# A change to a kernel

A Trainium2 kernel in Tile. Each change is traced through the code before it is run; then its result is given, and at the end why.

## The inputs

From the reference program:

~~~python
D_MODEL = 1024
BATCH = 1
SEQ = 256
DEPTH = 1
GRID_W = 64
N_MEM = 256
EPS = 1e-6
ATT_HEADS = 8
ATT_KV_HEADS = 2
ATT_HEAD_DIM = 64
ATT_WIDTH = ATT_HEADS * ATT_HEAD_DIM
KV_WIDTH = ATT_KV_HEADS * ATT_HEAD_DIM
ROPE_THETA = 10000.0
Q_BLOCK = 128
SGU_GROUPS = 4
SGU_WIDTH = 512
SGU_GROUP_CH = SGU_WIDTH // SGU_GROUPS
SGU_CHUNK = 128
IN_COLS = ATT_WIDTH + 2 * KV_WIDTH + 2 * SGU_WIDTH + 2 * D_MODEL
X_HEADS = 4
X_HEAD_DIM = 128
X_WIDTH = X_HEADS * X_HEAD_DIM
N_GROUPS = 4
EXPERTS_PER_GROUP = 4
N_EXPERTS = N_GROUPS * EXPERTS_PER_GROUP
TOP_K = 2
D_EXPERT = 512
DEPTH_2 = 2
N_MIXERS = 4
HEADS_PER_GROUP = 4
GROUP_WIDTH = D_MODEL // N_MIXERS
HD = GROUP_WIDTH // HEADS_PER_GROUP
MIX_WIDTH = N_MIXERS * GROUP_WIDTH
NSA_HEADS = HEADS_PER_GROUP
NSA_CMP_LEN = 32
NSA_CMP_STRIDE = 16
NSA_CMP_HIDDEN = 4 * HD
NSA_SEL_LEN = 64
NSA_TOPK = 16
NSA_WINDOW = 512
DIFF_HEADS = HEADS_PER_GROUP
DIFF_QK_DIM = HD // 2
DIFF_V_DIM = HD
GLA_HEADS = HEADS_PER_GROUP
HG_DK = HD
def setup_inputs(seed=0):
    out = dict(first_inputs(seed))
    for name, value in second_inputs(seed + 1).items():
        if name != "x":
            out[name + "_2"] = value
    return out
def setup_inputs(seed=0):
    import zlib
    import numpy as np
    out = dict(_drawn_inputs(seed))
    spreads = {}
    factors = {'nsa_qk_gain_2': 3.591,
     'diff_qk_gain_2': 3.562,
     'gla_norm_2': 2.947,
     'hgrn_norm_2': 3.634,
     'ple_norm_2': 19.249,
     'diff_lambda_2': 2.776,
     'diff_norm_2': 4.055}
    for name, (base, spread) in spreads.items():
        noise = np.random.default_rng([zlib.crc32(name.encode()), seed]).standard_normal(out[name].shape)
        drawn = base * np.exp(spread * noise) if base else spread * noise
        out[name] = __import__('jax').numpy.asarray(drawn.astype(out[name].dtype))
    for name, factor in factors.items():
        out[name] = (out[name] * factor).astype(out[name].dtype)
    return out
~~~

## The kernel

This version passes the check below. Parts that the changes do not touch are left out, as marked.

~~~python
import math
from contextlib import ExitStack, contextmanager
from functools import partial
from types import SimpleNamespace
import numpy as np
import concourse.bass as bass
import concourse.tile as tile
from concourse import mybir
from concourse._compat import with_exitstack
F32 = mybir.dt.float32
F32R = mybir.dt.float32r
BF16 = mybir.dt.bfloat16
# ... lines 13 to 30 left out
def _constants():
# ... lines 32 to 42 left out
    c["ahead"] = np.broadcast_to(np.where(np.arange(8) == 0, f(1000), f(0)), (128, 8))
# ... lines 44 to 87 left out
_ORDER2 = (
    "si di0 di1 gi nr sn ga dn s0 qk lq su l s1 s2 l64 c0 l32 dv l16 s3 d0 lv0 d1 d2 og0 c1 l8 l4 lv1 l2 og1 "
    "c2 l1 d3 l128 do c3 l0 m0 m1 lo m2 a0 e0 m3 a1 a2 b0 e1 b1 a3 e2 b2 e3 b3")
_TURN = (("u", 0), ("h", 1), ("v", 0), ("s", 2), ("d", 1))
MIX1 = dict(t8=3, t4=5, g8=2, e4=4, early=("rows", "qk", "sq", "w_sT", "v", "k_z", "g8", "e4", "tmp2"))
MIX2 = dict(t8=3, g3=3, g2=2, f4=2, qn=1, early=("at", "g3", "ld", "zg", "zh", "gqt", "gkt", "gb", "k2", "vsw", "nk_t", "nq_t", "hid", "cbl", "hv", "sm"))
_QPERM = np.concatenate([np.arange(h * 64, h * 64 + 64) for p in range(4) for h in (p, p + 4)])
def _layout(i):
# ... lines 96 to 118 left out
    gu = np.stack([i["w_gate"][0], i["w_up"][0]], 1).reshape(16, 2, 2, 4, 128, 512)
    a["w_gu1"] = gu.transpose(0, 1, 2, 4, 3, 5)
# ... lines 121 to 147 left out
    gu = np.stack([i["moe_w_gate_2"][0], i["moe_w_up_2"][0]], 1).reshape(8, 2, 2, 4, 128, 7, 512)
    a["w_gu2"] = gu.transpose(0, 5, 1, 2, 4, 3, 6)
# ... lines 150 to 162 left out
    def tile(self, shape, dt, name, tag=None, **k):
        return (self.first if (tag or name) in self.early else self.rest).tile(shape, dt, name=name, tag=tag or name, **k)
class _Prog:
    def __init__(self, ctx, tc, io, dump):
# ... lines 167 to 170 left out
        self.base = pool("raw", 4)
        self.raws = [self.base] * 4
        self.hls = self.hl = [pool("hl", 4)] * 4
        self.turn_of = self.turn_hl = 0
        self.ahead, self.once = [], []
        self.rs_ins = None
        self.sp = None
# ... lines 178 to 182 left out
        self.psD, self.psL = _Banks(pairs[0]), _Banks(pairs[1])
        self.psG = _Banks(ones[0], pairs[2], ones[1], pairs[2])
        self.psS, self.psO = _Banks(pairs[2], pairs[2], ones[0]), _Banks(ones[1])
        self.consts = self.cp.tile([128, _CW], F32, name="consts")
        self.ident = self.c("ident")
        self.x = self.cp.tile([128, 2, D], F32, name="xres")
# ... lines 189 to 194 stand in the diff
        nc.vector.memset(self.neghalf, -0.5)
        self.still = self.cp.tile([128, 128], BF16, name="still")
        nc.vector.memset(self.still, 0.0)
        self.mm_ins = None
        self.w_r = [self.cp.tile([128, 8, n], F32, name=f"w_r{n}") for n in (20, 8)]
        self.b_r = self.cp.tile([128, 20], F32, name="b_r")
        self.junk = self.cp.tile([128, D], BF16, name="junk")
    @contextmanager
    def phase(self, name, hl, raw=0, early=(), whole=False, **counts):
        self.counts = counts
        with ExitStack() as ctx:
            pool = lambda n, bufs: ctx.enter_context(self.tc.tile_pool(name=name + n, bufs=bufs))
            first, dead = self.raws, early and pool("_e", 2)
            if raw:
                self.raws = [pool("_r", raw)] * raw + first
            if whole:
                self.raws = self.raws + self.hls
            if hl:
                self.hl = self.hls + [pool("_w", hl)] * hl
            self.sp = _Tiles(early, dead, pool("", 2))
            self.turn_of = self.turn_hl = 0
            yield
            self.raws, self.hl = first, self.hls
        self.sp = None
# ... lines 219 to 224 left out
    def t8(self, name, dt=F32):
        return self.sp.tile([128, 2048], dt, name=name, tag="t8", bufs=self.counts["t8"])
# ... lines 227 to 229 left out
        return self.sp.tile(shape, dt, name=name, tag=tag, bufs=self.counts[tag])
    def bank(self, pool, name):
        return pool.take(name)
    def load(self, ap, cols=2048):
        if self.ahead:
            return self.ahead.pop(0)
        if self.turn_of == len(self.raws) and self.once:
            w = self.once.pop(0)
            self.nc.sync.dma_start(w[:, :cols], ap)
            return w
        w = self.raws[self.turn_of % len(self.raws)].tile([128, 2048], F32, name="raw")
# ... lines 241 to 254 left out
    def load_ahead(self, *aps):
        for ap in aps:
            w = self.base.tile([128, 2048], F32, name="raw")
            self.nc.sync.dma_start(w[:, :ap.shape[1]], ap)
            self.ahead.append(w)
    def split(self, src):
        nc = self.nc
        pool = self.hl[self.turn_hl % len(self.hl)]
        self.turn_hl += 1
        n = src.shape[1]
        wh = pool.tile([128, 1024], F32R, name="wh")[:, :n]
        wl = pool.tile([128, 1024], F32R, name="wl")[:, :n]
        hi = nc.scalar.copy(wh, src)
# ... lines 268 to 283 stand in the diff
                continue
            self.tc.add_manual_dep(i.ins, to.ins.name, mybir.DependencyInfo(
                mybir.DependencyClass.NoSync, mybir.DependencyReason.DATA), reason="issue order")
    def mm3(self, out, lhs, rhs, first, last):
        nc = self.nc
        nc.tensor.matmul(out, lhs[0], rhs[1], start=first, stop=False)
        nc.tensor.matmul(out, lhs[1], rhs[0], start=False, stop=False)
        self.mm_ins = nc.tensor.matmul(out, lhs[0], rhs[0], start=False, stop=last)
    def warm(self, n):
        ps = self.bank(self.psC, "ps_w")
        for _ in range(n):
            ins = self.nc.tensor.matmul(ps, self.still, self.still[:, None, :].to_broadcast([128, 4, 128]), start=True, stop=True)
            self.behind((ins,), (self.mm_ins,))
# ... lines 297 to 302 left out
    def rsqrt(self, dst, src, mul, add, n, pool=False):
# ... lines 304 to 317 left out
    def zero(self, t, to=0.0):
        self.behind((self.nc.gpsimd.memset(t, to),), (self.rs_ins,))
    def squares(self, c, n, ts=(0, 1)):
        w = D // n
        for t in ts:
            ins = self.nc.scalar.activation(self.junk[:, :w], self.x[:, t, c * w:(c + 1) * w], AF.Square,
                                            accum_out=self.ss[:, t, c:c + 1])
        self.ss_n = n
        return ins
# ... lines 327 to 330 left out
    def scale_by(self, x, rs):
        nc = self.nc
        xs = self.t8("xs").rearrange("p (t d) -> p t d", t=2)
# ... lines 334 to 338 left out
    def sum_x(self):
        if not self.ss_n:
            for c in range(4):
                self.squares(c, 4)
# ... lines 343 to 356 left out
    def split_evac(self, hi, lo, src, scale=None):
        nc = self.nc
        if scale is None:
            return nc.scalar.copy(hi, src), nc.vector.tensor_tensor(lo, src, hi.bitcast(F32), op=ALU.subtract)
        return (nc.scalar.activation(hi, src, AF.Identity, scale=scale),
                nc.vector.scalar_tensor_tensor(lo, src, scale, hi.bitcast(F32), op0=ALU.mult, op1=ALU.subtract))
    def transposed(self, xs, gain, pool=None, tag="t8"):
        nc = self.nc
        hi, lo = (self.tn(tag, "xt" + n, [128, 8, 256], F32R) for n in "hl")
        pool = pool or self.psA
        for k2 in range(4):
# ... lines 368 to 372 left out
            for k in range(2):
                kk = 2 * k2 + k
                ins = self.split_evac(hi[:, kk], lo[:, kk], ps[:, k], gain[:, kk:kk + 1])
        self.gates, self.tr_ins = [()] * 2 + [ins] * 8, ins
        return hi, lo
    def part_out(self, w, ps, xt, k0, n, g, first, last):
        nc = self.nc
        for t in range(2):
            for k in range(n):
                self.mm3(ps[:, t], [a[:, k0 + k, t * 128:(t + 1) * 128] for a in xt],
                         [a[:, k * 256:(k + 1) * 256] for a in w], first and k + t == 0, last and t == 1 and k + 1 == n)
        if last:
            xs = self.x[:, :, g * 256:(g + 1) * 256]
            nc.vector.tensor_tensor(xs, xs, ps, op=ALU.add)
            self.squares(g, 4)
    def turned(self, src, name, pool):
        ps = self.bank(pool, name).rearrange("p (c t) -> p c t", c=2)
# ... lines 390 to 393 left out
    def attend(self, sc):
# ... lines 395 to 404 left out
        ps = self.turned(lambda c, t: pr[:, t, c * 128:(c + 1) * 128], "ps_p", self.psS)
        p_t = self.sp.tile([128, 2, 256], F32, name="p_t", bufs=4)
        nc.scalar.copy(p_t, ps)
        return p_t
    def mixer1(self):
# ... lines 410 to 425 left out
        def mem_norm():
            mem = self.t8("mem").rearrange("p (t d) -> p t d", t=2)
# ... lines 428 to 432 left out
        def cross_k(g):
            if g == 0:
                v.ck_t = self.t4("ck_t", [128, 4, 256])
            nc.scalar.copy(v.ck_t[:, 2 * g:2 * g + 2], cols_of(v.mt, io["w_ckv"][g], "ps_ck"))
        def cross_v(g):
            if g == 0:
                v.cv = self.t4("cv", [128, 2, 512])
            nc.scalar.copy(v.cv[:, :, g * 256:(g + 1) * 256], rows_of(v.mt, io["w_ckv"][2 + g], "ps_cv"))
# ... lines 441 to 456 left out
        def qkv(g):
# ... lines 458 to 460 left out
            if g < 2:
                nc.scalar.copy(v.qk[:, :, g * 256:(g + 1) * 256], ps)
            else:
                nc.scalar.copy(v.qk[:, :, 512:640], ps[:, :, :128])
                nc.scalar.copy(v.v, ps[:, :, 128:])
# ... lines 466 to 489 left out
        def rotate():
            qk = v.qk
            ssq = self.sp.tile([128, 2, 10], F32, name="ssq")
            for t in range(2):
                sq = self.sp.tile([128, 10, 64], F32, name="sq", bufs=1)
                nc.scalar.activation(sq.rearrange("p h d -> p (h d)"), qk[:, t], AF.Square)
                nc.vector.tensor_reduce(ssq[:, t], sq, axis=AX.X, op=ALU.add)
# ... lines 497 to 500 left out
            for t in range(2):
                sq = self.sp.tile([128, 10, 64], F32, name="sq", bufs=1)
                for n, h0, h1 in (("q", 0, 8), ("k", 8, 10)):
                    ct, st = v.tab[n]
                    sh = [128, h1 - h0, 32]
                    for e in range(2):
                        nc.gpsimd.tensor_tensor(sq[:, h0:h1, e::2], qk4[:, t, h0:h1, 1 - e::2],
# ... lines 508 to 510 left out
                nc.vector.tensor_tensor(qk4[:, t], qk4[:, t], sq, op=ALU.add)
# ... lines 512 to 524 left out
        def head(h):
# ... lines 526 to 533 left out
            if h == 1:
                v.ot = [self.t4("o" + a, [128, 4, 256], F32R) for a in "hl"]
# ... lines 536 to 540 left out
            self.split_evac(v.ot[0][:, p], v.ot[1][:, p], o)
        def unit_mix(g2):
            if g2 == 0:
                v.st = [self.tn("e4", "s" + a, [128, 4, 256], F32R) for a in "hl"]
# ... lines 545 to 558 left out
            self.split_evac(v.st[0][:, sl], v.st[1][:, sl], tmp)
        def gate(g):
            if g == 0:
                v.gates = [self.tn("g8", "gates", [128, 2048]).rearrange("p (m a t) -> p m a t", m=4, a=2) for _ in range(2)]
            nc.scalar.activation(v.gates[g % 4 // 2][:, 2 * (g % 2):2 * (g % 2) + 2, g // 4], cols_of(v.xt, w_in[7 + g], "ps_g"),
                                 AF.Tanh, scale=0.5)
        def merge(mm):
            g, m = divmod(mm, 4)
            if mm == 0:
                v.mg = [self.t8("mg" + a, F32R).rearrange("p (k t) -> p k t", k=8) for a in "hl"]
# ... lines 569 to 574 left out
            nc.vector.scalar_tensor_tensor(tmp, v.gates[g][:, m], 1.0, ps, op0=ALU.add, op1=ALU.mult)
            nc.vector.tensor_tensor(tmp[:, 0], tmp[:, 0], tmp[:, 1], op=ALU.add)
            nc.scalar.activation(v.mg[0][:, mm], tmp[:, 0], AF.Copy, scale=0.5)
            nc.vector.scalar_tensor_tensor(v.mg[1][:, mm], tmp[:, 0], 0.5, v.mg[0][:, mm].bitcast(F32),
                                           op0=ALU.mult, op1=ALU.subtract)
        def out(g, i):
            if i == 0:
# ... lines 582 to 584 left out
                v.out.append((w, self.bank(self.psA, "ps_r").rearrange("p (t c) -> p t c", t=2)))
# ... lines 586 to 590 left out
        def cross_q(g):
            if g == 0:
                v.q_t = self.t4("q_t", [128, 4, 256])
                v.ot = [self.t4("o" + a, [128, 4, 256], F32R) for a in "hl"]
            nc.scalar.mul(v.q_t[:, 2 * g:2 * g + 2], cols_of(v.xt, io["w_cq"][g], "ps_cq"), 128 ** -0.5)
        def cross_head(h):
# ... lines 597 to 603 left out
            self.split_evac(v.ot[0][:, h], v.ot[1][:, h], o)
        def cross_out(i):
# ... lines 606 to 608 left out
            for g in range(2):
                w = self.split(v.wc[g][:, i * 1024:(i + 1) * 1024])
                for t in range(2):
# ... lines 612 to 614 left out
                    if i == 1:
                        xs = self.x[:, t, g * 512:(g + 1) * 512]
                        nc.vector.tensor_tensor(xs, xs, v.pc[g][t], op=ALU.add)
                        self.squares(g, 2, (t,))
# ... lines 619 to 643 left out
    def logits(self, gain, wr, n, xt):
# ... lines 645 to 647 left out
        for k2 in range(4):
            ps = self.turned(lambda c, t: self.x[:, t, (2 * k2 + c) * 128:(2 * k2 + c + 1) * 128], "ps_tr", self.psA)
            self.xt_ins = (
                nc.scalar.activation(xt[:, 2 * k2], ps[:, 0], AF.Identity, scale=gain[:, 2 * k2:2 * k2 + 1]),
                nc.vector.tensor_scalar(xt[:, 2 * k2 + 1], ps[:, 1], gain[:, 2 * k2 + 1:2 * k2 + 2], None, op0=ALU.mult))
# ... lines 653 to 658 left out
    def fill(self, n=1):
        for _ in range(n):
            if self.side:
                self.side.pop(0)()
# ... lines 663 to 695 left out
        ps = self.bank(self.psC, "ps_rk")[:, :2 * n].rearrange("p (t n) -> p t n", t=2)
        before = self.c("before").bitcast(BF16)
# ... lines 698 to 703 left out
    def split_rows(self, rs):
# ... lines 705 to 707 left out
        for t in range(2):
            for c in range(2):
                sl = slice(c * 512, (c + 1) * 512)
                hi = nc.scalar.activation(h[:, t, sl], self.x[:, t, sl], AF.Copy, scale=rs[:, t:t + 1])
                if t + c == 0:
                    self.behind((hi,), self.xt_ins)
        def low(t, c, last=None):
            sl = slice(c * 512, (c + 1) * 512)
            ins = nc.vector.scalar_tensor_tensor(l[:, t, sl], self.x[:, t, sl], rs[:, t:t + 1], h[:, t, sl].bitcast(F32),
                                                 op0=ALU.mult, op1=ALU.subtract)
            self.behind((ins,), (last,))
            return ins
        return (h, l), low, hi
    def gate_splits(self, rows, low, ev):
        self.last_ev = ev[7]
        self.gates = [(rows, low), (rows, ev[0][1]), (rows, ev[2][1]), (ev[1][0], ev[4][1]), (ev[4][0], ev[6][1]), ev[7]]
    def tokens_of(self, mask, n):
        ps = self.bank(self.psC, "ps_ct")[:, :n]
        for t in range(2):
            self.nc.tensor.matmul(ps, self.c("before").bitcast(BF16)[:, 128:], mask[:, t], start=t == 0, stop=t == 1)
# ... lines 728 to 735 left out
    def overflow(self, flag, parts, gain, comb, past, n, nf, gu, down):
        nc, tc = self.nc, self.tc
        over = self.small("over", 2, n)
        nc.vector.scalar_tensor_tensor(over, past[0], past[1], comb, op0=ALU.is_gt, op1=ALU.mult)
        some = nc.values_load(flag[0:1, 0:1])
        raws, self.raws, ahead, self.ahead = self.raws, [r for r in self.raws if r not in (self.base, self.hls[0])], self.ahead, []
        with tc.If(some > 0):
            idr = self.sp.tile([128, 128], F32R, name="idr", bufs=1)
            nc.vector.tensor_copy(idr, self.ident)
            xt = self.t8("xo").rearrange("p (k t) -> p k t", k=8)
            for k in range(8):
# ... lines 747 to 751 left out
                nc.scalar.activation(xt[:, k], ps, AF.Identity, scale=gain[:, k:k + 1])
# ... lines 753 to 755 left out
            with tc.For_i(0, n, 1) as e:
# ... lines 757 to 759 left out
                for f in range(nf):
                    acc = []
                    for a, pool in ((0, self.psB), (1, self.psC)):
                        self.turn_of = 0
                        w = [self.load(gu(e, f, a, c)).rearrange("p (k c) -> p k c", k=4) for c in range(2)]
# ... lines 765 to 769 left out
                        acc.append(pss)
                    ht = self.t8("hto")[:, :1024].rearrange("p (k t) -> p k t", k=4)
                    for m in range(2):
                        sl = slice(2 * m, 2 * m + 2)
                        nc.scalar.activation(ht[:, sl], acc[0][m], AF.Silu)
                        nc.vector.tensor_tensor(ht[:, sl], ht[:, sl], acc[1][m], op=ALU.mult)
                    for c in range(2):
                        w = self.load(down(e, f, c))
                        for q, k, h, r in self.down_parts(w, nf, c):
                            for t in range(2):
                                nc.tensor.matmul(y[2 * t + h], ht[:, k, t * 128:(t + 1) * 128], r,
                                                 start=f == 0 and k == 0, stop=f == nf - 1 and k == 3)
                for t in range(2):
                    for c in range(2):
                        xo = self.x[:, t, c * 512:(c + 1) * 512]
                        nc.vector.scalar_tensor_tensor(xo, y[2 * t + c], oc[:, t:t + 1], xo, op0=ALU.mult, op1=ALU.add)
            for c in range(2):
                self.squares(c, 2)
        self.raws, self.ahead = raws, ahead
# ... lines 789 to 792 left out
    def moe1(self):
        nc, io = self.nc, self.io
        gain = self.gcols[:, 3]
        rs = self.rstd_x()
        self.once = [self.t8("x_t")]
        ps = self.logits(gain, self.w_r[0], 20, self.once[0])
# ... lines 799 to 810 left out
        for t in range(2):
            ins = nc.vector.scalar_tensor_tensor(groups(mask)[:, t], r[:, t, 1:], 1.5, selb[:, t], op0=ALU.is_lt, op1=ALU.mult)
        low(1, 0, ins)
# ... lines 814 to 821 left out
        comb = self.small("comb", 2, 16)
        nc.vector.tensor_tensor(groups(comb), w4[:, :, None, :].to_broadcast(sh), groups(mask), op=ALU.mult)
        self.dump("comb", comb)
        y = [self.bank(self.psA, "ps_y") for _ in range(4)]
        st = {}
        def places(g):
# ... lines 828 to 832 left out
            st["xe", g] = self.t8("xe").rearrange("p (k e s) -> p k e s", k=8, e=4)
        def gather(g, k):
            oh, xe = st["oh", g], st["xe", g]
# ... lines 836 to 838 left out
            if k % 2:
                nc.vector.tensor_scalar(xe[:, k], ps, gain[:, k:k + 1], None, op0=ALU.mult)
            else:
                nc.scalar.activation(xe[:, k], ps, AF.Identity, scale=gain[:, k:k + 1])
        def turn(j):
# ... lines 844 to 847 left out
            for t in range(2):
                nc.tensor.matmul(ps[:, 256:258], oh[:, t], comb[:, t, 2 * j:2 * j + 2], start=t == 0, stop=t == 1)
# ... lines 850 to 856 left out
        def products(ps, xs, aps, first=True, last=True):
# ... lines 858 to 862 left out
        def up(j, a):
            xe = st["xe", j // 2]
# ... lines 865 to 874 left out
        def hidden(j):
# ... lines 876 to 878 left out
            ht = self.sp.tile([128, 4, 128], F32, name="ht")
            nc.scalar.copy(ht.rearrange("p f s -> p (f s)"), pt)
            st["ht", j] = ht
        def down(j):
            ht = st["ht", j]
# ... lines 884 to 957 left out
    def head_rstd(self, name, x, d, pool=True):
# ... lines 959 to 961 left out
        for t in range(2):
            sq = self.sp.tile([128, 512], F32, name="hsq", tag="pr", bufs=3)
# ... lines 964 to 968 left out
    def mixer2(self, l):
# ... lines 970 to 1053 left out
        def diff(h):
# ... lines 1055 to 1061 left out
            nc.scalar.copy(v.od[:, h // 2], self.pair_out((v.pd, pt), (vs, vs)))
        def narrow():
            w = self.weights(io[f"w_sm_{l}"], 8)
            ps = self.bank(self.psD, "ps_sm").rearrange("p (m t) -> p m t", m=2)
# ... lines 1066 to 1069 left out
            for j in range(2):
                nc.vector.tensor_copy(v.k2[:64, j], ps[64 * j:64 * j + 64, 0])
                nc.scalar.copy(v.k2[64:, j, :255], ps[64 * j:64 * j + 64, 0, 1:])
            v.sm = self.sp.tile([28, 256], F32, name="sm", bufs=1)
            nc.vector.tensor_copy(v.sm, ps[:28, 1])
        def gate_in():
            v.zz = self.tn("g3", "zz", [128, 2, 384])
            nc.scalar.copy(v.zz[:, :, :256], rows_of(0, "ps_rf"))
        def gates():
# ... lines 1079 to 1086 left out
            nc.scalar.activation(v.ng, ps2[:, :64].rearrange("p (t c) -> p t c", t=2)[:, :, 16:28], AF.Tanh, scale=0.5)
# ... lines 1088 to 1091 left out
            nc.scalar.activation(kh, zz[:, :, :256], AF.Tanh, scale=0.5)
            v.lg = lg = self.tn("g3", "lg", [128, 2, 384])
            ab = self.tn("g3", "ab", [128, 2, 384])
            lo = 256 * l
            nc.scalar.activation(ab[:, :, lo:], zz[:, :, lo:], AF.Abs)
            nc.scalar.activation(ab[:, :, lo:], ab[:, :, lo:], AF.Exp, scale=-1.0)
# ... lines 1098 to 1120 left out
            nc.scalar.activation(ab[:, :, lo:], ab[:, :, lo:], AF.Ln, bias=1.0)
            nc.vector.scalar_tensor_tensor(lg[:, :, lo:], zz[:, :, lo:], 0.0, ab[:, :, lo:], op0=ALU.min, op1=ALU.subtract)
            nc.vector.tensor_scalar(lg[:, :, 256:], lg[:, :, 256:], 1.0 / 16, None, op0=ALU.mult)
            self.dump(f"lg{l}", lg)
        def linear_qk():
# ... lines 1126 to 1128 left out
            nc.scalar.copy(v.kt[:, 2], ps[:, 1])
        def linear_q():
            nc.scalar.copy(v.qt[:, :2], cols_of(2, "ps_rq"))
        def sums():
# ... lines 1133 to 1137 left out
            nc.scalar.copy(v.kt[:, :2], ps)
            for c0, c1 in ((0, 2), (2, 3)):
# ... lines 1140 to 1144 left out
                nc.scalar.copy(b[:, c0:c1], ps[:, :c1 - c0])
            v.level = self.linear_attention(v.qt, v.kt, b)
        def linear_v(g):
            if g == 0:
                v.vv = self.tn("f4", "vv", [128, 2, 512])
            nc.scalar.copy(v.vv[:, :, g * 256:(g + 1) * 256], rows_of(8 + g, "ps_vv"))
# ... lines 1151 to 1154 left out
        def out_gate(g):
# ... lines 1156 to 1161 left out
            nc.scalar.activation(og, ps, AF.Tanh, scale=0.5)
# ... lines 1163 to 1179 left out
        def to_mix(c2):
            if not hasattr(v, "mix"):
                v.mix = [self.t8("mix", F32R).rearrange("p (k t) -> p k t", k=8) for _ in range(2)]
            if c2 == 0:
                ps = o_s
            elif c2 == 1:
# ... lines 1186 to 1189 left out
            self.split_evac(v.mix[0][:, sl], v.mix[1][:, sl], ps)
        def out(g, m):
            if g not in v.out:
                w = self.load(io[f"w_out2_{l}"][g].rearrange("p k c -> p (k c)"))
                bank = self.bank((self.psD, self.psD, self.psO, self.psL)[g], "ps_r").rearrange("p (t c) -> p t c", t=2)
# ... lines 1195 to 1200 left out
        steps = dict(si=sparse_in, sn=sparse_norm, dn=diff_norm, dv=diff_v, nr=narrow, gi=gate_in, ga=gates, qk=linear_qk,
                     lq=linear_q, su=sums, do=diff_out, lo=linear_out)
# ... lines 1203 to 1215 left out
    def linear_attention(self, qt, kt, b):
# ... lines 1217 to 1219 left out
        for _ in range(2):
# ... lines 1221 to 1226 left out
            zs.append((zg, zh))
            xk.append(x)
# ... lines 1229 to 1256 left out
        def level(lv, vv=None, out=None):
# ... lines 1258 to 1265 left out
            if lv == 0:
                for c in range(2):
# ... lines 1268 to 1273 left out
                    nc.scalar.copy(out[:, 2 * c:2 * c + 2], ps)
# ... lines 1275 to 1287 left out
            nc.scalar.activation(blk(d)[:, :, :lv], blk(d)[:, :, :lv], AF.Exp, scale=-1.0)
            nc.vector.tensor_tensor(blk(x)[:, :, :lv], blk(kt)[:, :, :lv], blk(d)[:, :, :lv], op=ALU.mult)
            fill_z(z, d, lv)
            if lv == 128:
                ps = self.bank(self.psL, "ps_lg").rearrange("p (h t) -> p h t", h=4)
                nc.tensor.matmul(ps, x[:, 2, :128], z[0].rearrange("p h i t -> p h (i t)"), start=True, stop=True)
                nc.scalar.copy(at[:, :4, 1], ps)
# ... lines 1295 to 1298 left out
                nc.scalar.copy(at[:, 4:, 1], ps)
# ... lines 1300 to 1303 left out
            for i in range(2):
                ps = scores(x, z, i).rearrange("p h (n s) -> p h n s", s=lv)
                if lv >= 32:
                    for n in range(64 // lv):
                        r = slice(2 * n * lv, 2 * n * lv + lv)
                        nc.scalar.copy(at[r, :, 2 * i, (2 * n + 1) * lv:(2 * n + 2) * lv], ps[r, :, n])
# ... lines 1310 to 1313 left out
    def compressed(self, l, k2, pos, cw2, gc, q_t, ng, out):
        nc, io = self.nc, self.io
        ps = self.bank(self.psD, "ps_ch").rearrange("p (j c) -> p j c", j=2)
# ... lines 1317 to 1329 left out
        nc.scalar.copy(hid, ps)
# ... lines 1331 to 1333 left out
        ps = self.bank(self.psD, "ps_cht")[:, :128].rearrange("p (j c n) -> p j c n", j=2, c=2)
# ... lines 1335 to 1339 left out
        nc.scalar.activation(th, ps[:, :, :, :15], AF.Tanh, scale=0.5)
# ... lines 1341 to 1345 left out
        ps = self.bank(self.psD, "ps_cc")
# ... lines 1347 to 1352 left out
        for h in range(4):
            nc.scalar.copy(vc[32 * h:32 * h + 32, h], ps[32 * h:32 * h + 32, 64:128])
# ... lines 1355 to 1363 left out
        ps = self.bank(self.psD, "ps_kct")
        nc.tensor.transpose(ps[:, :15], kc.rearrange("p a d -> p (a d)"), self.ident[:15, :15])
        for a in range(2):
            r = slice(64 * a, 64 * a + 64)
            nc.scalar.activation(kct[r, a, :15], ps[r, :15], AF.Identity, scale=gc[r, 3:4])
# ... lines 1369 to 1371 left out
        ps = self.bank(self.psD, "ps_cs")[:, :128].rearrange("p (t h n) -> p t h n", t=2, h=4)
# ... lines 1373 to 1390 left out
        ps = self.bank(self.psD, "ps_pc")
# ... lines 1392 to 1394 left out
        nc.scalar.copy(pct, ps[:, :256])
        ps = self.bank(self.psD, "ps_co").rearrange("p (c t) -> p c t", c=2)
        for c in range(2):
            nc.tensor.matmul(ps[:, c], vc[:, 2 * c:2 * c + 2].rearrange("p h d -> p (h d)"), pct, start=True, stop=True)
        nc.vector.tensor_tensor(out, out, ps, op=ALU.add)
# ... lines 1400 to 1408 left out
    def sparse_head(self, q_t, k_t, ng, h):
# ... lines 1410 to 1416 left out
        for t in range(2):
# ... lines 1418 to 1425 left out
            prs.append(pr)
# ... lines 1427 to 1432 left out
        for br in range(2):
# ... lines 1434 to 1436 left out
            nc.scalar.copy(pts[:, br], ps[:, :3])
        return pts
    def diff_head(self, l, q_t, k_t, lam):
# ... lines 1440 to 1445 left out
        self.behind((nc.vector.tensor_tensor(lm, l4[:, :, 0], l4[:, :, 1], op=ALU.mult),), self.tr_ins[1:])
# ... lines 1447 to 1450 left out
        def head(h):
# ... lines 1452 to 1454 left out
            for c in range(2):
# ... lines 1456 to 1469 left out
                prs.append(pr)
# ... lines 1471 to 1473 left out
            for c in range(2):
# ... lines 1475 to 1480 left out
                nc.scalar.copy(pts[:, c], ps[:, :3])
            return pts
        return head
    def ple_rows(self, l):
# ... lines 1485 to 1489 left out
        for t in range(2):
            for c in range(2):
# ... lines 1492 to 1495 left out
                nc.scalar.copy(pp[:, t, c * 512:(c + 1) * 512], ps)
        return pp
    def ple(self, l, pp=None):
# ... lines 1499 to 1504 left out
        for g in range(4):
# ... lines 1506 to 1511 left out
            nc.scalar.activation(th, ps, AF.Tanh, scale=0.5)
            nc.vector.scalar_tensor_tensor(th, th, 1.0, pp[:, :, sl], op0=ALU.add, op1=ALU.mult)
            nc.vector.scalar_tensor_tensor(self.x[:, :, sl], th, 0.5, self.x[:, :, sl], op0=ALU.mult, op1=ALU.add)
            if l == 0:
                self.squares(g, 4)
# ... lines 1517 to 1519 left out
    def ffn(self):
# ... lines 1521 to 1525 left out
        for j in range(14):
# ... lines 1527 to 1529 left out
            hl = self.sp.tile([128, 2, 256], F32R, name="ffl")
            for m in range(2):
# ... lines 1532 to 1535 left out
                nc.scalar.activation(sg, ps[:, 0], AF.Silu)
                nc.vector.tensor_tensor(sg, sg, ps[:, 1], op=ALU.mult)
                nc.scalar.copy(hh[:, m], sg)
                nc.vector.tensor_tensor(hl[:, m], sg, hh[:, m].bitcast(F32), op=ALU.subtract)
            wd = self.weights(io["w_fd"][j], 2)
            for k in range(2):
                for t in range(2):
                    for c in range(2):
                        self.mm3(y[2 * t + c], [a[:, k, t * 128:(t + 1) * 128] for a in (hh, hl)],
                                 wd(k, c * 512, (c + 1) * 512), j + k == 0, j == 13 and k == 1)
        for t in range(2):
            for c in range(2):
                xs = self.x[:, t, c * 512:(c + 1) * 512]
                nc.vector.tensor_tensor(xs, xs, y[2 * t + c], op=ALU.add)
                self.squares(c, 2, (t,))
        self.dump("h0b", self.x)
        return pp
    def moe2(self):
        nc, io = self.nc, self.io
        gain = self.gcols[:, 8]
        rs = self.rstd_x()
        self.once = [self.t8("once"), self.t8("x_t")]
        ps = self.logits(gain, self.w_r[1], 8, self.once[1])
# ... lines 1559 to 1563 left out
        ins = nc.vector.tensor_scalar(mask, self.before(lg), 1.5, None, op0=ALU.is_lt)
        low(1, 0, ins)
        rk = self.ranks(mask, 8)
        comb = self.top2(lg, 8, mask)
        st = {}
        def order():
            cnt = self.tokens_of(mask, 8)
            place, c8 = self.c("place"), self.small("cnt8", 8)
            nc.vector.tensor_tensor(c8, cnt, self.c("ahead"), op=ALU.add)
# ... lines 1573 to 1581 left out
            for n, a in (("rk_o", rk), ("comb_o", comb)):
# ... lines 1583 to 1594 left out
        def load_order():
            _, e = nc.values_load_multi_w_load_instructions(st["idx"][0:1, :], engines=(mybir.EngineType.SP,), min_val=0, max_val=7)
# ... lines 1597 to 1602 left out
        def places(g):
# ... lines 1604 to 1606 left out
            ins = nc.vector.tensor_tensor(oh, self.c("slots")[:, None, None, :w].to_broadcast([128, 2, n, w]),
                                          r[:, :, p:p + n, None].to_broadcast([128, 2, n, w]), op=ALU.is_equal)
            if g != "f":
                self.behind((ins,), self.last_ev[1:])
            st["oh", g] = oh
            if g == "p":
                st["xe", 6] = self.sp.tile([128, 8, 128], F32, name="xp", bufs=1)
                return ins
            for i in range(n):
                st["oh", p + i] = oh[:, :, i]
                xe = self.t8("xe", F32R)
                st["xe", p + i] = [xe[:, h * 1024:(h + 1) * 1024].rearrange("p (k s) -> p k s", k=8) for h in range(2)]
            return ins
        def gather(g, k):
            p, n, w = groups[g]
            oh = st["oh", g].rearrange("p t e s -> p t (e s)")
            ps = self.bank(self.psG if g == "f" else self.psC, "ps_ga")[:, :n * w]
            for i, (t, h) in enumerate((t, h) for t in range(2) for h in range(2)):
# ... lines 1625 to 1636 stand in the diff
                nc.tensor.transpose(ps[:, t * 128:(t + 1) * 128], st["oh", p][:, t].bitcast(F32), self.ident)
            oht = self.sp.tile([128, 256], F32R, name="oht", bufs=1)
            nc.scalar.copy(oht, ps[:, :256])
            st["oht", p] = oht
        def turn_narrow():
            oh = st["oh", "p"].rearrange("p t e s -> p t (e s)").bitcast(F32)
# ... lines 1643 to 1645 left out
            for t in range(2):
                nc.tensor.matmul(ps[:, 256:258], oh[:, t], st["comb_o"][:, t, 6:8], start=t == 0, stop=t == 1)
            oht = self.sp.tile([128, 256], F32R, name="ohtn", bufs=1)
            cw = self.small("cw", 1)
            nc.scalar.copy(oht, ps[:, :256])
            for b in range(2):
                r = slice(64 * b, 64 * b + 64)
                nc.scalar.copy(cw[r], ps[r, 256 + b:257 + b])
            st["oht", 6] = oht, cw
        def products(out, xs, kt, aps, first, last):
            ws = [self.load(ap.rearrange("p k c -> p (k c)")) for ap in aps]
            n = 4 // kt
            for k in range(kt):
                for i in range(n):
                    for b in range(2):
                        sl = slice(64 * b, 64 * b + 64)
                        ins = nc.tensor.matmul(out[i][sl], xs(k, sl), ws[b][:, (n * k + i) * 512:(n * k + i + 1) * 512],
                                               start=first and k == 0, stop=last and k == kt - 1)
                        self.behind((ins,), (self.mm_ins,))
                        self.mm_ins = ins
        def narrow(f, part):
            both = range(2)
            if part < 2:
                ps = self.bank(self.psD, "ps_gn")
                for c in both:
                    products([ps], lambda k, sl: st["xe", 6][:, 4 * c + k, sl], 4,
# ... lines 1672 to 1681 stand in the diff
            for c in both:
                products(st["yd", 6], lambda k, sl: st["htn"][:, 2 * c + k, sl], 2,
                         [of("w_d2", 6 + b, f, c) for b in both], f + c == 0, f == 6 and c == 1)
            if f == 6:
# ... lines 1686 to 1693 stand in the diff
                ins = nc.tensor.transpose(ps[:, k * 128:(k + 1) * 128], h[:, k * 128:(k + 1) * 128], self.ident)
                self.behind((ins,), (self.mm_ins,))
            return ps
# ... lines 1697 to 1723 stand in the diff
            if f == 0:
                st["yd", p] = [self.bank(self.psB, "ps_yd") for _ in range(2)]
            yd, ht = st["yd", p], st["ht", n]
            for c in range(2):
                w = self.weights(of("w_d2", p, f, c), 2)
                for k in range(2):
                    for i in range(2):
                        self.mm3(yd[i], [x[:, 2 * c + k] for x in ht], w(k, i * 512, (i + 1) * 512),
                                 f + c + k == 0, f == 6 and c + k == 2)
            if f == 6:
                finish(p, yd)
        def finish(p, yd, scale=None):
# ... lines 1736 to 1742 stand in the diff
            ps = self.bank(self.psC, "ps_sc")
            oht = st["oht", p][0] if p == 6 else st["oht", p]
            for i in range(2):
                ins = nc.tensor.matmul(ps, oht[:, t * 128:(t + 1) * 128], st["o", p][c][i], start=i == 0, stop=i == 1)
# ... lines 1747 to 1759 stand in the diff
        at = {(0, 3): "a", (2, 3): "b", (4, 3): "c"}
        for n in range(43):
            if n == 1:
                load_order()
                places("p")
                self.side += [partial(gather, "p", k) for k in range(8)]
            if n < 42:
                p, f = divmod(n, 7)
                if f == 2:
                    self.side.append(partial(turn, p))
                if n == 5:
                    self.side.append(turn_narrow)
                if (p, f) in at:
                    self.fill(99)
                    g = at[p, f]
                    places(g)
# ... lines 1776 to 1788 stand in the diff
                      lambda e, f, a, c: io["w_gu2"][bass.ds(e, 1), f, a, c].rearrange("o p k c -> (o p) (k c)"),
                      lambda e, f, c: io["w_d2"][bass.ds(e, 1), f, c].rearrange("o p k c -> (o p) (k c)"))
        self.dump("h1b", self.x)
@with_exitstack
def tile_two_blocks(ctx, tc, io, out, dump=None, start=None):
    p = _Prog(ctx, tc, io, dump)
    p.out = out
    def block1():
        with p.phase("mix1", 1, **MIX1):
            p.mixer1()
        with p.phase("moe1", 0, raw=6, whole=True, t8=3):
            p.moe1()
    def layer0():
        with p.phase("mix2_0", 0, **MIX2):
            p.first_norm = not start
            p.mixer2(0)
        with p.phase("ffn", 4, t8=3):
            p.ple(0, p.ffn())
# ... lines 1807 to 1813 stand in the diff
    if start and start != "block1":
        p.load_consts()
        p.load_x()
    for f in (block1, layer0, layer1):
        if not start or f.__name__ == start:
            f()
    if start and start != "layer1":
# ... lines 1821 to 1835 left out
~~~

## The check

Each version is built for the chip and then run in the instruction-level simulator with its race detector on. The run must end, and the outputs must be finite and agree with the reference within bounds. A version can fail by a data race, a semaphore race, a deadlock, NaN or inf, wrong values, a read of memory that it has not written, or a refusal by the build. The simulator fills memory that was never written with NaN and refuses most reads of bytes that still belong to an earlier tile. Tile gives a tile its slot at its first write; tiles of one tag take their slots in the order in which the code first writes them, while other ready work may be reordered; a deadlock over slots is found when the kernel is built.

## Change 1, to the kernel above

~~~diff
--- before.py
+++ after.py
@@ -189,6 +189,7 @@
         self.ss = self.cp.tile([128, 2, 4], F32, name="ss_x")
         self.ss_n, self.gates = 0, []
         self.side = []
+        self.late, self.last_split = [], None
         self.first_norm = False
         self.gcols = self.cp.tile([128, 10, 8], F32, name="gcols")
         self.neghalf = self.cp.tile([128, 32], F32, name="neghalf")
@@ -268,16 +269,28 @@
         lo = nc.vector.tensor_tensor(wl, src, wh.bitcast(F32), op=ALU.subtract)
         if self.gates:
             self.behind((hi, lo), self.gates.pop(0))
+        self.last_split = hi, lo
         return wh, wl
     def weights(self, ap, kt):
         cols = ap.shape[2]
         w = self.load(ap.rearrange("p k c -> p (k c)"), kt * cols)
         n = kt // 2 * cols
         tiles = [self.split(w[:, i * n:(i + 1) * n]) for i in range(2)]
+        self.run_late()
         def at(k, c0=0, c1=cols):
             o = k % (kt // 2) * cols
             return [t[:, o + c0:o + c1] for t in tiles[k // (kt // 2)]]
         return at
+    def later(self, chunks, do):
+        self.late.append([chunks, do])
+    def run_late(self, whole=False):
+        due, self.late = self.late, []
+        for n, do in due:
+            if whole or n <= 1:
+                for ins in do():
+                    self.behind((ins,), (self.last_split[0 if ins.ins.engine == mybir.EngineType.Activation else 1],))
+            else:
+                self.late.append([n - 1, do])
     def behind(self, ins, last):
         for i, to in zip(ins, last):
             if not to:
@@ -1625,12 +1638,17 @@
                 ins = nc.tensor.matmul(ps, parts[h][:, t, k * 128:(k + 1) * 128], oh[:, t], start=i == 0, stop=i == 3)
                 if g != "f":
                     self.behind((ins,), (self.mm_ins,))
-            if g == "p":
-                return nc.scalar.activation(st["xe", 6][:, k], ps, AF.Identity, scale=gain[:, k:k + 1])
-            for i in range(n):
-                xe = st["xe", p + i]
-                ins = self.split_evac(xe[0][:, k], xe[1][:, k], ps[:, i * 128:(i + 1) * 128], gain[:, k:k + 1])
-            return ins
+            def empty():
+                if g == "p":
+                    return nc.scalar.activation(st["xe", 6][:, k], ps, AF.Identity, scale=gain[:, k:k + 1]),
+                ins = ()
+                for i in range(n):
+                    xe = st["xe", p + i]
+                    ins += self.split_evac(xe[0][:, k], xe[1][:, k], ps[:, i * 128:(i + 1) * 128], gain[:, k:k + 1])
+                return ins
+            if g == "f":
+                return empty()
+            self.later(1, empty)
         def turn(p):
             ps = self.bank(self.psC, "ps_oh")
             for t in range(2):
@@ -1672,10 +1690,11 @@
                              [of("w_gu2", 6 + b, f, part, c) for b in both], c == 0, c == 1)
                 if part == 0:
                     st["hn"] = self.sp.tile([128, 512], F32, name="hn", bufs=1)
-                    nc.scalar.activation(st["hn"], ps, AF.Silu)
+                    self.later(ahead, lambda: (nc.scalar.activation(st["hn"], ps, AF.Silu),))
                     return
-                nc.vector.tensor_tensor(st["hn"], st["hn"], ps, op=ALU.mult)
-                self.side.insert(0, turn_hn)
+                hn = st["hn"]
+                self.later(ahead, lambda: (nc.vector.tensor_tensor(hn, hn, ps, op=ALU.mult),))
+                turns.append(turn_hn)
                 return
             if f == 0:
                 st["yd", 6] = [self.bank(self.psL, "ps_yn") for _ in both]
@@ -1686,8 +1705,8 @@
                 finish(6, st["yd", 6], st["oht", 6][1])
         def turn_hn():
             ps = turned(st["hn"])
-            st["htn"] = self.sp.tile([128, 4, 128], F32, name="htn", tag="hn", bufs=1)
-            nc.scalar.copy(st["htn"].rearrange("p k s -> p (k s)"), ps)
+            htn = st["htn"] = self.sp.tile([128, 4, 128], F32, name="htn", tag="hn", bufs=1)
+            self.later(ahead - 1, lambda: (nc.scalar.copy(htn.rearrange("p k s -> p (k s)"), ps),))
         def turned(h):
             ps = self.bank(self.psC, "ps_ht")
             for k in range(4):
@@ -1697,27 +1716,31 @@
         def up(n):
             p, f = divmod(n, 7)
             xe = st["xe", p]
-            gu = []
+            h = self.sp.tile([128, 512], F32, name="he", bufs=1)
             for a in range(2):
-                ps = self.bank(self.psD, "ps_gu")
                 for c in range(2):
                     w = self.weights(of("w_gu2", p, f, a, c), 4)
+                    if c == 0:
+                        ps = self.bank(self.psD, "ps_gu")
                     for k in range(4):
                         self.mm3(ps, [x[:, 4 * c + k] for x in xe], w(k), c + k == 0, c == 1 and k == 3)
                     if 2 * a + c == 1:
                         turn_h(n - 1)
-                    self.fill()
-                gu.append(ps)
-            h = self.sp.tile([128, 512], F32, name="he", bufs=1)
-            nc.scalar.activation(h, gu[0], AF.Silu)
-            nc.vector.tensor_tensor(h, h, gu[1], op=ALU.mult)
+                    elif 2 * a + c == 3 and turns:
+                        turns.pop(0)()
+                    else:
+                        self.fill()
+                if a == 0:
+                    self.later(ahead - 1, lambda ps=ps: (nc.scalar.activation(h, ps, AF.Silu),))
+                else:
+                    self.later(ahead - 1, lambda ps=ps: (nc.vector.tensor_tensor(h, h, ps, op=ALU.mult),))
             st["h", n] = h
         def turn_h(n):
             if n < 0:
                 return
             ps = turned(st["h", n])
             ht = [self.sp.tile([128, 4, 128], F32R, name="ht" + i) for i in "hl"]
-            self.split_evac(*(t.rearrange("p k s -> p (k s)") for t in ht), ps)
+            self.later(ahead - 1, lambda: self.split_evac(*(t.rearrange("p k s -> p (k s)") for t in ht), ps))
             st["ht", n] = ht
         def down(n):
             p, f = divmod(n, 7)
@@ -1736,7 +1759,7 @@
             st["o", p] = []
             for c in range(2):
                 o = [self.sp.tile([128, 512], F32R, name="oe" + i, tag="oe", bufs=3) for i in "hl"]
-                self.split_evac(o[0], o[1], yd[c], scale)
+                self.later(1 + c, lambda o=o, y=yd[c]: self.split_evac(o[0], o[1], y, scale))
                 st["o", p].append(o)
             self.side += [partial(scatter, p, c, t) for c in range(2) for t in range(2)]
         def scatter(p, c, t):
@@ -1747,13 +1770,16 @@
                 self.behind((ins,), (self.mm_ins,))
                 self.mm_ins = ins
             xo = self.x[:, t, c * 512:(c + 1) * 512]
-            if p == 6:
-                add = nc.vector.tensor_tensor(xo, xo, ps, op=ALU.add)
+            def empty():
+                if p == 6:
+                    return nc.vector.tensor_tensor(xo, xo, ps, op=ALU.add),
+                w = comb[:, t, 0:1] if p == 0 else st["comb_o"][:, t, p:p + 1]
+                return nc.vector.scalar_tensor_tensor(xo, ps, w, xo, op0=ALU.mult, op1=ALU.add),
+            if p == 5:
+                st["last"] = *empty(), self.squares(c, 2, (t,))
             else:
-                w = comb[:, t, 0:1] if p == 0 else st["comb_o"][:, t, p:p + 1]
-                add = nc.vector.scalar_tensor_tensor(xo, ps, w, xo, op0=ALU.mult, op1=ALU.add)
-            if p == 5:
-                st["last"] = self.squares(c, 2, (t,)), add
+                self.later(1, empty)
+        turns, ahead = [], len(self.hl) // 2
         thirds = {round(2 + 1.85 * i): divmod(i, 3) for i in range(21)}
         self.gate_splits(rows, low(1, 1, places("f")), [gather("f", k) for k in range(8)])
         order()
@@ -1776,13 +1802,17 @@
                     self.side += [partial(gather, g, k) for k in range(8)]
                 up(n)
             else:
+                self.run_late(True)
                 turn_h(n - 1)
+                self.run_late(True)
             if n > 0:
                 down(n - 1)
             if n in thirds:
                 narrow(*thirds[n])
+        self.run_late(True)
         self.fill(99)
-        self.gates = [(), st["last"], st["last"]]
+        add, sq = st["last"]
+        self.gates = [(), (sq, add), (sq, add)]
         flat = lambda a: a.rearrange("p k c -> p (k c)")
         self.load_ahead(flat(io["p_t_1"]), flat(io["w_pp_1"]), flat(io["w_ple_1"][0]), flat(io["w_ple_1"][1]))
         self.overflow(st["flag"], parts, gain, comb, (st["past"], 64 - 1000.5), 8, 7,
@@ -1807,7 +1837,7 @@
     def layer1():
         with p.phase("mix2_1", 0, **MIX2):
             p.mixer2(1)
-        with p.phase("moe2", 0, raw=6, t8=4):
+        with p.phase("moe2", 2, raw=4, t8=4):
             p.moe2()
         with p.phase("ple1", 2, t8=3):
             p.ple(1)
~~~

### Trace

1. The hunks in order.
- `__init__` adds `self.late` and `self.last_split`.
- `split` records `(hi, lo)`. `weights` calls `run_late()` after its two splits. `later` and `run_late` queue closures by a count of `weights` calls.
- `gather` defers its evacuation with `later(1, ...)` except for group "f". This touches tile `xp` (`st["xe", 6]`), the `xe` tiles and a psC bank.
- `narrow` defers the Silu and the multiply into `hn` by `ahead`. `turn_hn` moves from `side` to `turns`, and its copy into `htn` (tag "hn", bufs=1) is deferred.
- `up` creates `he` early and takes its psD bank after the first weights. It now makes `turn_h`, `turns.pop` and `fill` alternatives, and defers Silu and multiply.
- `turn_h`, `finish` and `scatter` defer their evacuations. `ahead = len(self.hl) // 2`.
- The main loop adds three `run_late(True)`. `st["last"]` is unpacked as `add, sq`.
- Phase moe2 changes from `hl=0, raw=6` to `hl=2, raw=4`.

2. Value of `ahead`. `self.hls` has 4 entries, and `self.hl = self.hls + [pool]*2` gives 6, so `ahead` is 3 and `ahead - 1` is 2. A closure queued with 1 runs at the next `weights` call, with 2 at the second, with 3 at the third. `up` makes four such calls (W1 to W4) and `down(n-1)` makes two (W5, W6). `narrow` uses `products`, which calls `load` and not `weights`, so it runs nothing late.

3. Is `h` written before `turn_h` reads it? In `up(0)`, Silu is queued after W2 and runs at W4. The multiply is queued after W4 with count 2. There is no `down(-1)`, so it runs at W2 of `up(1)`, before that trip's `turn_h(0)`, which follows the W2 matmuls. In a middle trip the multiply runs at W6 of `down(n-1)`, before `turn_h(n)`. With `bufs=1`, the next `he` is first written at W4 of `up(n+1)`, after `turn_h(n)` has read the old one. Order holds.

4. Is `ht` written before `down`? `turn_h(n-1)` queues after W2 with count 2, so it runs at W4 of `up(n)`, and `down(n-1)` follows. At n=42 the second `run_late(True)` writes it before `down(41)`. This is in order too.

5. When do the gathers of "p" finish, compared with the first read of `xp`? At n=1, `self.side += [partial(gather, "p", k) for k in range(8)]` queues eight. Any item already queued could only delay them. The old `up` called `self.fill()` at every one of four (a, c) positions, so n=1 and n=2 popped 4 + 4 = 8 gathers.

The new code is `if 2 * a + c == 1: turn_h(n - 1)`, `elif 2 * a + c == 3 and turns: ...`, `else: self.fill()`. Position 1 no longer fills. `turns` is empty through n=2, since only `narrow` with part 1 appends to it. Positions 0, 2 and 3 fill.
- n=1: gathers k=0, 1, 2.
- n=2: `f == 2` appends `turn(0)` behind the remaining gathers. Then come gathers k=3, 4, 5.
- Left in `side`: gathers 6, 7 and `turn(0)`.

6. Does anything drain them before `narrow`? `down` has no `fill` in its printed body. Inside the main loop `self.fill(99)` runs only for `(p, f) in at`, whose first key is (0, 3), so n=3. `fill` itself pops one item per call. At n=2 nothing else pops.

7. When is `xp` read? `thirds = {round(2 + 1.85 * i): divmod(i, 3) ...}` has key 2 with value (0, 0). So at n=2, after `down(1)`, `narrow(0, 0)` runs. Its loop is `for c in both: products([ps], lambda k, sl: st["xe", 6][:, 4 * c + k, sl], 4, ...)`. With c=1 and k=2, 3 it reads chunks 6 and 7 of the [128, 8, 128] tile.

The only printed writer of `xp` is `nc.scalar.activation(st["xe", 6][:, k], ps, AF.Identity, ...)` inside `empty`, one chunk per gather. Gathers 0 to 5 are evacuated: the last, k=5, is queued after W4 of n=2 and runs at W5. Gathers 6 and 7 have not even been traced. Their writes come at n=3 or later, behind the read in program order. Tile orders by traced accesses, so it cannot turn this into a read after write.

8. Could `xp` hold something valid there? `places("p")` only makes the tile (`bufs=1`) and returns; no printed line clears it. The tile is taken once, so no earlier trip supplies those bytes. Chunks 6 and 7 of its slot hold either never-written memory or what an earlier tile left. The first matmul with k=2, c=1 in `narrow(0, 0)` reads them on every schedule.

9. Remaining places: narrow chain. `hn` Silu from n=2 runs at W3 of n=3. The multiply from n=4 runs at W3 of n=5, and `turn_hn` pops after W4 of n=5. `htn` is written at W6 of n=5 and read at n=6. The closer pair n=8, 9 still has Silu at W3 of n=9 before the part 1 multiply is queued. No fault appears.

10. `finish(0)` at n=7 queues `o` with counts 1 and 2, so W1 and W2 of n=8. The earliest scatter for c=0 is the fill after W1, and c=1 comes later. `finish(6)` at n=39 gets W1 and W2 of n=40, with three fills in each of n=40 and n=41 for its four scatters. At the end `run_late(True)` writes the `o` of p=5 before `fill(99)`, and p=5 scatters evacuate directly. `*empty(), self.squares(...)` gives `(add, sq)`, matching the unpacking.

11. Space: two `_w` buffers of wh and wl at 4 KiB each add 16 KiB per partition, and two fewer 8 KiB raw tiles take 16 KiB away. The sum is unchanged. The `_Banks` body is left out, so bank deadlock cannot be settled from the printed lines.

12. Weighing. The lost fill at position 1 makes `narrow(0, 0)` consume `xp[:, 6]` and `xp[:, 7]` before any instruction writes them. This is certain on every schedule, and it is met at n=2 of moe2. The forecast is a refused read of unwritten or leftover bytes; NaN in the sums is the alternative face of the same fault.

Verdict before the run: it reads memory that it has not written, or goes out of bounds (chance of passing: 4 in 100).

### Result

The version read memory that it had not written, or went out of bounds.

~~~text
RuntimeError: Attempt to read data for sbuf tensor xp_11205 (id: 1329) accessed memory that's potentially conflicting with
  - dq_t_9348 (line 164, id: 1117)
~~~

## Trying a fix

Steps 5 to 8 found this. The message's reader, `xp_11205`, is `st["xe", 6]`; chunks 6 and 7 are unwritten when `narrow(0, 0)` reads them at n=2. The bytes still belong to `dq_t_9348`, an earlier tile. The repair tried here supplies lost pops before `down(1)`, whose `weights` calls run the evacuations.

~~~diff
--- before.py
+++ after.py
@@ -1802,4 +1802,6 @@
                     self.side += [partial(gather, g, k) for k in range(8)]
                 up(n)
+                if n < 3:
+                    self.fill()
             else:
                 self.run_late(True)
~~~

Trips 0, 1 and 2 again pop four items each: gathers 0 to 3 at n=1 and 4 to 7 at n=2. Gather 7 is evacuated at the first `weights` call of `down(1)`, before `narrow(0, 0)`. The new risk is two psC banks waiting for evacuation at once, but `turn_h` and the following fill already do that. No tile is added. A later fault may still be hidden, over banks or the deferred queue. Chance of passing: 77 in 100.

The patched version passed the check.

The run confirms that the missing pops were the fault and that the bank and queue risks did not come about; the patched version was not run on a chip. The patch cures the fault and keeps every deferral, but leaves no spare pop. "Trips 0, 1 and 2 again pop four items each" says more than the printed lines show for trip 0: they first queue a `side` item at n=1, so only its four calls are certain. The count of eight pops also takes `side` to be empty when the gathers are queued, which rests on lines left out, such as parts of `order`.

## Why change 1 failed

The deciding rule comes from the code and the check's statement: most reads, this matmul's among them, may use only bytes that the tile's own earlier instructions wrote, and Tile orders such a read only behind writes traced before it. Before the change, the four fills of each `up` gave exactly the eight pops needed, and each `gather` evacuated at once.

A chip would be harmed too (not run): the code gives the matmuls leftover bytes as an operand, and no later printed line repairs the product.

The trace in hindsight. The forecast was right, and steps 5 to 7 decided it. Step 8 left open whether the bytes were unwritten or another tile's; the message settles that they were an earlier tile's. Step 11 left a bank deadlock open because the `_Banks` body is not printed; the failing version already got through the build to a refused read, and the patched version passed the whole check. The trace named no second fault, and none showed. Steps 9 and 10 recount correctly, though the tightest narrow pair, parts 1 and 2 at n=32 and n=33, was not tried there; it also closes, with `htn` written at the sixth `weights` call of n=33.

To carry over. When a change removes or makes conditional a call that drains a work queue, or defers the writes queued in it, recount the pops before the first consumer against the queued writers and whatever stands ahead of them, and see that each deferred write is traced before that consumer.
